# A change to a kernel

A Trainium2 kernel in Tile. Each change is traced through the code before it is run; then its result is given, and at the end why.

## The inputs

From the reference program:

~~~python
D_MODEL = 1024
BATCH = 1
SEQ = 512
DEPTH = 1
DEC_BATCH = 8
DEC_SEQ = 8
PAST_LEN = 4096
PAGE_SIZE = 128
CHUNK = 128
GM_WIDTH = D_MODEL
GM_GROUPS = 8
GM_GROUP_DIM = GM_WIDTH // GM_GROUPS
RET_HEADS = 8
RET_DK = D_MODEL // RET_HEADS
RET_DV = 2 * RET_DK
RET_QK = RET_HEADS * RET_DK
RET_V = RET_HEADS * RET_DV
D_FF = 2816
N_MOD = 9
EPS = 1e-6
ROPE_BASE = 10000.0
IN_SIZES = (GM_WIDTH, GM_WIDTH, RET_QK, RET_QK, RET_V, RET_V, D_MODEL, D_MODEL)
IN_COLS = sum(IN_SIZES)
SPLIT_POINTS = tuple(int(s) for s in np.cumsum(IN_SIZES)[:-1])
kernel_name = "hybrid_gmlp_retention_macaron_adaln_step"
_drawn_inputs = setup_inputs
def setup_inputs(seed: int = 0) -> dict:
    key = jax.random.key(seed)
    ks = jax.random.split(key, 32)
    f32 = jnp.float32
    def nrm(k, shape, scale):
        return jax.random.normal(k, shape, f32) * scale
    def gain(k, shape):
        return 1.0 + 0.02 * jax.random.normal(k, shape, f32)
    return {
        "x_prompt": nrm(ks[0], (BATCH, SEQ, D_MODEL), 1.0),
        "x_sample": nrm(ks[1], (DEC_BATCH, DEC_SEQ, D_MODEL), 1.0),
        "state_ret": nrm(ks[2], (DEPTH, DEC_BATCH, RET_HEADS, RET_DK, RET_DV), 0.5),
        "c_prompt": nrm(ks[3], (BATCH, D_MODEL), 1.0),
        "c_sample": nrm(ks[4], (DEC_BATCH, D_MODEL), 1.0),
        "w_ada": nrm(ks[5], (DEPTH, D_MODEL, N_MOD * D_MODEL), 0.5 * D_MODEL ** -0.5),
        "b_ada": nrm(ks[6], (DEPTH, N_MOD * D_MODEL), 0.01),
        "n1_g": gain(ks[7], (DEPTH, D_MODEL)),
        "w1_gate": nrm(ks[8], (DEPTH, D_MODEL, D_FF), D_MODEL ** -0.5),
        "w1_up": nrm(ks[9], (DEPTH, D_MODEL, D_FF), D_MODEL ** -0.5),
        "w1_down": nrm(ks[10], (DEPTH, D_FF, D_MODEL), D_FF ** -0.5),
        "nm_g": gain(ks[11], (DEPTH, D_MODEL)),
        "w_in": nrm(ks[12], (DEPTH, D_MODEL, IN_COLS), D_MODEL ** -0.5),
        "gm_ln_g": gain(ks[13], (DEPTH, GM_WIDTH)),
        "gm_ln_b": nrm(ks[14], (DEPTH, GM_WIDTH), 0.01),
        "gm_ws": nrm(ks[15], (DEPTH, GM_GROUPS, CHUNK, CHUNK), CHUNK ** -0.5),
        "gm_bs": gain(ks[16], (DEPTH, GM_GROUPS, CHUNK)),
        "w_a": nrm(ks[17], (DEPTH, GM_WIDTH, D_MODEL), GM_WIDTH ** -0.5),
        "w_b": nrm(ks[18], (DEPTH, RET_V, D_MODEL), RET_V ** -0.5),
        "w_o": nrm(ks[19], (DEPTH, D_MODEL, D_MODEL), D_MODEL ** -0.5),
        "n2_g": gain(ks[20], (DEPTH, D_MODEL)),
        "w2_gate": nrm(ks[21], (DEPTH, D_MODEL, D_FF), D_MODEL ** -0.5),
        "w2_up": nrm(ks[22], (DEPTH, D_MODEL, D_FF), D_MODEL ** -0.5),
        "w2_down": nrm(ks[23], (DEPTH, D_FF, D_MODEL), D_FF ** -0.5),
        "final_g": gain(ks[24], (D_MODEL,)),
    }
def setup_inputs(seed=0):
    import zlib
    import numpy as np
    out = dict(_drawn_inputs(seed))
    spreads = {}
    factors = {'n1_g': 8.0,
     'gm_ln_g': 20.668,
     'gm_ln_b': 43.274,
     'gm_bs': 172.276,
     'n2_g': 23.904,
     'final_g': 23.395,
     'w_b': 3.228}
    for name, (base, spread) in spreads.items():
        noise = np.random.default_rng([zlib.crc32(name.encode()), seed]).standard_normal(out[name].shape)
        drawn = base * np.exp(spread * noise) if base else spread * noise
        out[name] = __import__('jax').numpy.asarray(drawn.astype(out[name].dtype))
    for name, factor in factors.items():
        out[name] = (out[name] * factor).astype(out[name].dtype)
    return out
~~~

## The kernel

This version passes the check below. Parts that the changes do not touch are left out, as marked.

~~~python
from contextlib import ExitStack
import concourse.bass as bass
import concourse.tile as tile
from concourse import bass_utils, mybir
from concourse.masks import make_identity
from concourse._compat import with_exitstack
F32 = mybir.dt.float32
F32R = mybir.dt.float32r
AF = mybir.ActivationFunctionType
ALU = mybir.AluOpType
PSUM = bass.MemoryType.PSUM
DRAM = bass.MemoryType.DRAM
P = 128
D = 1024
KC = D // P
NP = 512
NB = 8
LS = 8
NS = NB * LS
T = NP + NS
H = T // 2
FF = 2816
FC = FF // P
HEADS = 8
DV = 256
EPS = 1e-6
NT = 5
# ... lines 28 to 42 stand in the diff
    count = [0]
# ... lines 44 to 65 stand in the diff
    def load_w(src, k0, kc, c0, cols, eng=None):
        return split_w(load_raw(src, k0, kc, c0, cols), eng)
    def split(hi, lo, src):
        ACT.copy(out=hi, in_=src)
        DVE.tensor_tensor(out=lo, in0=src, in1=hi.bitcast(F32), op=ALU.subtract)
    class Chained:
        def __init__(self, eng):
            self.eng, self.on, self.last = eng, False, None
# ... lines 74 to 90 left out
    side = []
    def start(gen, delay=0.0):
        side.append([gen, delay])
        return gen
    def tick(us):
        for s in list(side):
            s[1] -= us
            while s in side and s[1] <= 0:
                try:
                    s[1] += next(s[0])
                except StopIteration:
                    side.remove(s)
    def finish(*gens):
        for s in list(side):
            if not gens or s[0] in gens:
                for _ in s[0]:
                    pass
# ... lines 108 to 114 stand in the diff
    ones = cst.tile([P, P], F32, name="ones")
    POOL.memset(ones, 1.0)
    onesr = cst.tile([P, P], F32R, name="onesr")
    POOL.tensor_copy(out=onesr, in_=ones)
    epsT = cst.tile([P, 1], F32, name="epsT")
    POOL.memset(epsT, EPS)
# ... lines 121 to 129 stand in the diff
    ss = cst.tile([P, 2, NT], F32, name="ss")
    POOL.memset(ss, 1.0)
# ... lines 132 to 138 stand in the diff
    ACT.on = True
    ACT.activation(out=c9, in_=c9, func=AF.Silu)
    psc = bank()
    for k in range(KC):
        PE.transpose(psc[:, k * 9:(k + 1) * 9], in_=c9[:, k, :], identity=ident[0:9, 0:9])
    DVE.tensor_copy(out=cs[:, :, 0:9], in_=psc[:, 0:72].rearrange("p (k c) -> p k c", c=9))
    def ada_mm(ps, k, w):
        g = k % 4
        PE.matmul(
# ... lines 148 to 154 stand in the diff
        for j in range(4):
            PE.transpose(p2[:, j * P:(j + 1) * P], in_=M[:, j * P:(j + 1) * P], identity=ident)
        t = tp.tile([P, 4, 9], F32, tag="m", name=nm("m"), bufs=2)
        DVE.tensor_reduce(
            out=t, in_=p2.rearrange("p (j g x) -> p j x g", j=4, g=4)[:, :, 0:9, :],
            axis=mybir.AxisListType.X, op=ALU.add,
        )
        DVE.tensor_tensor(out=dst, in0=t if len(dst.shape) == 3 else t.rearrange("p (m j) c -> p m j c", m=2),
# ... lines 163 to 181 stand in the diff
        yield pause
# ... lines 183 to 189 stand in the diff
                    :, 0:2, p * 256:(p + 1) * 256],
            )
            ws.append(w)
        yield 0.0
        ps = bank()
        for k in range(KC):
# ... lines 196 to 200 left out
    def ada_rest(strips, pause):
        for s in strips:
            yield from ada_strip(s, pause)
# ... lines 204 to 211 left out
    def scaled(idx, f):
        t = cst.tile([P, KC, 9], F32, name=nm("gate"))
        DVE.tensor_scalar(out=t, in0=mT[:, idx * 8:(idx + 1) * 8, :], scalar1=f, scalar2=None, op0=ALU.mult)
        return t
    def bl(ap):
        return ap.rearrange("p (b l) -> p b l", l=LS)
    def bc(ap):
        return ap.unsqueeze(2).broadcast_to([P, NB, LS])
    class Norm:
        def __init__(self, eng=POOL):
            self.n = [0, 0]
            self.eng = eng
# ... lines 224 to 230 stand in the diff
            else:
                t = half()
                ACT.activation(out=t, in_=x[:, HALF[h]], func=AF.Square)
                (DVE if self.n[h] == KC - 1 else self.eng).tensor_tensor(
                    out=self.acc[h], in0=self.acc[h], in1=t, op=ALU.add
                )
            self.n[h] += 1
        def rstd(self, h):
            ps = bank()
            PE.matmul(ps[:, :H], lhsT=ones, rhs=self.acc[h], start=True, stop=True)
            return rsqrt(ps[:, :H], D, H)
# ... lines 242 to 245 left out
        DVE.scalar_tensor_tensor(out=t, in0=r, scalar=-0.5 / n, in1=r, op0=ALU.mult, op1=ALU.mult)
        DVE.scalar_tensor_tensor(out=t, in0=src, scalar=n * EPS, in1=t, op0=ALU.add, op1=ALU.mult)
        DVE.scalar_tensor_tensor(out=r, in0=t, scalar=1.5, in1=r, op0=ALU.add, op1=ALU.mult)
        return r
    def modulate(xs, c, h, r, g, sh, xa=None):
        w = H if h == 0 else NP - H
        o = h * H
        hh, hl = X[c]
        if xa is None:
            t = half()
            DVE.scalar_tensor_tensor(
                out=t[:, :w], in0=xs[c][:, o:o + w], scalar=g[:, c, 0:1], in1=r[:, :w], op0=ALU.mult, op1=ALU.mult
            )
        else:
            t = xa
            POOL.tensor_tensor(out=t[:, :w], in0=t[:, :w], in1=r[:, :w], op=ALU.mult)
        b = mT[:, sh * 8 + c, 0:1]
        ACT.activation(out=hh[:, o:o + w], in_=t[:, :w], func=AF.Identity, bias=b)
        DVE.scalar_tensor_tensor(
            out=hl[:, o:o + w], in0=t[:, :w], scalar=b, in1=hh[:, o:o + w].bitcast(F32),
            op0=ALU.add, op1=ALU.subtract,
# ... lines 267 to 273 stand in the diff
        for m, op in ((g[:, c0:c1, 1:9], ALU.mult), (mT[:, sh * 8 + c0:sh * 8 + c1, 1:9], ALU.add)):
            DVE.tensor_tensor(out=u4, in0=u4, in1=m.unsqueeze(3).broadcast_to([P, n, NB, LS]), op=op)
        hi, lo = XX[:, 0, c0:c1, NP:T], XX[:, 1, c0:c1, NP:T]
        ACT.copy(out=hi, in_=u)
        DVE.tensor_tensor(out=lo, in0=u, in1=hi.bitcast(F32), op=ALU.subtract)
        if hs is not None:
            ACT.copy(out=hs[:, c0:c1, 0:NS], in_=u)
            ACT.copy(out=hs[:, c0:c1, NS:P], in_=lo.bitcast(F32))
    def resid(x, ps, c, h, g):
        w = H if h == 0 else NP - H
        o = h * H
        DVE.scalar_tensor_tensor(
# ... lines 286 to 292 stand in the diff
        ps = bank() if ps is None else ps
        wh, wl = w
        for k in ks or range(kc):
            xh, xl = X[k]
            for z, (s, m) in enumerate(((wh, xh), (wh, xl), (wl, xh))):
                PE.matmul(
                    ps[:, :H], lhsT=s[:, k, c0:c0 + P], rhs=m[:, HALF[h]],
                    start=k == 0 and z == 0, stop=k == kc - 1 and z == 2,
                )
        return ps
    def block(ws, h, ks=range(KC), banks=None):
        banks = [bank() for _ in ws] if banks is None else banks
        for k in ks:
            for w, ps in zip(ws, banks):
                proj(w, X, h, ks=[k], ps=ps)
            tick(len(ws) * cost(1))
        return banks
    def warm(func):
        t = tp.tile([P, 1], F32, tag="rf", name=nm("warm"), bufs=5)
        ACT.activation(out=t, in_=epsT, func=func)
    def cost(kc):
# ... lines 314 to 319 stand in the diff
        w = H if h == 0 else NP - H
        xa = {}
        ACT.on = True
        for c in range(KC - 2, KC):
            xa[c] = half()
            ACT.activation(
                out=xa[c][:, :w], in_=xs[c][:, h * H:h * H + w], func=AF.Copy, scale=g()[:, c, 0:1]
            )
        for c in range(KC):
            modulate(xs, c, h, r, g(), sh, xa.get(c))
            if h == 1 and c in (0, SG - 1):
                modulate_samples(xs, c and SG, SG if c == 0 else KC, r, g(), sh, hs)
        ACT.on = False
        yield 0.0
    def memo(f):
        kept = []
        def get():
            if not kept:
# ... lines 338 to 401 stand in the diff
            ACT.activation(
                out=XX[0:m, 0, 6 + i, 0:512], in_=xtok[n, i], func=AF.Square, accum_out=ss[0:m, i, n:n + 1]
            )
    psS = bank()
    for c in range(KC):
        ps = bank()
        for n in range(4):
            PE.transpose(
                ps[:, n * P:(n + 1) * P], in_=xtok[n, c // 4][:, (c % 4) * P:(c % 4 + 1) * P], identity=ident
            )
        PE.transpose(
            psS[:, c * NS:(c + 1) * NS], in_=xtok[4, c // 4][:, (c % 4) * P:(c % 4 + 1) * P],
# ... lines 414 to 420 stand in the diff
    DVE.scalar_tensor_tensor(out=t5, in0=r5, scalar=-0.5 / D, in1=r5, op0=ALU.mult, op1=ALU.mult)
# ... lines 422 to 428 stand in the diff
        DVE.tensor_scalar(out=dg[0:m, 0:m], in0=ident[0:m, 0:m], scalar1=r5[0:m, n:n + 1], scalar2=None, op0=ALU.mult)
        if n % 4 == 0:
            ps = bank()
        PE.matmul(ps[:, n % 4 * P:n % 4 * P + m], lhsT=ones[0:m, :], rhs=dg[0:m, 0:m], start=True, stop=True)
        if n >= 3:
            ACT.copy(out=rowr[:, (n // 4) * NP:n * P + m], in_=ps[:, 0:n % 4 * P + m])
    r1 = [rowr[:, HALF[h]] for h in range(2)]
# ... lines 436 to 441 stand in the diff
        c0, c1 = 2 * p, 2 * p + 2
        DVE.scalar_tensor_tensor(
# ... lines 444 to 484 stand in the diff
    def rotary(ps, dst, h):
        t1, t2 = half(), half()
        DVE.tensor_tensor(out=t1, in0=ps[:, :H], in1=rope[:, 0, HALF[h]], op=ALU.mult)
        DVE.tensor_tensor(out=t2[0:64], in0=ps[64:128, :H], in1=rope[64:128, 1, HALF[h]], op=ALU.mult)
        DVE.tensor_tensor(out=t2[64:128], in0=ps[0:64, :H], in1=rope[0:64, 1, HALF[h]], op=ALU.mult)
        POOL.tensor_tensor(out=dst[:, HALF[h]], in0=t1, in1=t2, op=ALU.add)
    lg = [1.0 - 2.0 ** (-5 - i) for i in range(HEADS)]
    def project(hd):
# ... lines 493 to 495 left out
        wg = [load_w(win, 0, KC, RG0 + hd * DV + e * P, P, eng if e == 0 else DVE) for e in range(2)]
        q, k = slot([P, T]), slot([P, T])
        rg = [slot([P, T]) for _ in range(2)]
        ws = (wq, wk, wg[0], wg[1])
        def done(i, h, ps, us=cost(KC)):
            if i < 2:
                rotary(ps, (q, k)[i], h)
            else:
                ACT.activation(out=rg[i - 2][:, HALF[h]], in_=ps[:, :H], func=AF.Silu)
            tick(us)
        if hd == 0:
            for h in range(2):
                for i, ps in enumerate(block(ws[:3], h)):
# ... lines 509 to 516 stand in the diff
            for i in range(4):
                for h in range(2):
                    done(i, h, proj(ws[i], X, h))
        wv = [load_w(win, 4 * i, 4, RV0 + hd * DV, DV) for i in range(2)]
        rv = [slot([P, 2, DV]), slot([P, 2, DV])]
        rt = rts[0]
        rvs = rt.tile([P, DV], F32, tag="rvs", name=nm("rvs"), bufs=2)
        for n in range(4):
            ps = bank()
            i = 0
            for kk in range(KC):
                wh, wl = (w[:, kk % 4, :] for w in wv[kk // 4])
                xh, xl = (x[:, n * P:(n + 1) * P] for x in X[kk])
# ... lines 530 to 534 left out
        ps = bank()
        i = 0
        for kk in range(KC):
# ... lines 538 to 541 left out
        ACT.copy(out=sw[0:NS, :DV], in_=ps[NS:P, :DV])
        ACT.copy(out=sw[NS:P, :DV], in_=ps[0:NS, :DV])
        DVE.tensor_tensor(out=rvs, in0=ps[:, :DV], in1=sw[:, :DV], op=ALU.add)
        tick(16 * 0.109)
        return q, k, rg, rv, rvs
    def core(hd, q, k, rg, rv, rvs, OB):
        rt, selI = rts
# ... lines 549 to 555 left out
        ps = bank()
# ... lines 557 to 564 left out
        ps = bank()
        PE.matmul(ps[0:NS, 0:NS], lhsT=k[:, NP:T], rhs=q[:, NP:T], start=True, stop=True)
        scs = rt.tile([NS, NS], F32, tag="scs", name=nm("scs"), bufs=2)
        DVE.tensor_tensor(out=scs, in0=ps[0:NS, 0:NS], in1=hc[0:NS, P:P + NS], op=ALU.mult)
# ... lines 569 to 578 left out
        ps = bank()
# ... lines 580 to 591 left out
        ps = bank()
# ... lines 593 to 597 left out
        ACT.copy(out=vx, in_=rvs.unsqueeze(1).broadcast_to([P, 2, DV]))
# ... lines 599 to 613 left out
        S = []
# ... lines 615 to 617 left out
            t = rt.tile([P, DV], F32, tag="S", name=nm("S"), bufs=4)
# ... lines 619 to 637 left out
        ACT.copy(out=oi, in_=pi[:, 0:P])
# ... lines 639 to 641 left out
        for e in range(2):
            ps = bank()
            ins = [PE.matmul(ps[:, 0:NS], lhsT=rvs[0:NS, e * P:(e + 1) * P], rhs=scs, start=True, stop=False,
                             skip_group_check=True)]
# ... lines 646 to 666 left out
        DVE.tensor_tensor(out=sq[0], in0=sq[0], in1=sq[1], op=ALU.add)
        sqr = [slot([P, T], F32R) for _ in range(2)]
        split(sqr[0], sqr[1], sq[0])
        for j in range(4):
# ... lines 671 to 675 left out
            s2 = S0[j].rearrange("p b e -> p (b e)")
# ... lines 677 to 681 left out
        for _ in range(2):
# ... lines 683 to 719 left out
    def values(i):
        ws = [load_w(win, 2 * kk, 2, V0 + i * 512, 512) for kk in range(4)]
        for n in range(NT):
            ps = bank()
            for kx in range(KC):
                w = ws[kx // 2]
                if n < 4:
                    xh, xl = (x[:, n * P:(n + 1) * P] for x in X[kx])
# ... lines 728 to 743 left out
            v[n, i] = t
            tick(24 * 0.216)
    values(0)
    values(1)
    finish(prev[0])
# ... lines 749 to 755 stand in the diff
    nc.sync.dma_start(out=wraw, in_=a["gm_wsT"])
    ws8 = gp.tile([NS, 8, LS], F32, name="ws8")
    for b in range(NB):
        nc.sync.dma_start(out=ws8[b * LS:(b + 1) * LS], in_=a["gm_wsT"][0:LS, :, 0:LS])
    bs = gp.tile([P, 8, P], F32, name="bs")
# ... lines 761 to 771 left out
        DVE.bn_aggr(out=mv[0:m, n, :], in_=stats[0:m, n])
    DVE.tensor_scalar(out=var, in0=mv[:, :, 1], scalar1=EPS, scalar2=None, op0=ALU.add)
    I32 = mybir.dt.int32
    DVE.tensor_scalar(out=t5.bitcast(I32), in0=var.bitcast(I32), scalar1=1, scalar2=None, op0=ALU.logical_shift_right)
# ... lines 776 to 778 left out
    for _ in range(4):
        DVE.scalar_tensor_tensor(out=t5, in0=rs, scalar=-0.5, in1=rs, op0=ALU.mult, op1=ALU.mult)
        DVE.tensor_tensor(out=t5, in0=t5, in1=var, op=ALU.mult)
        DVE.scalar_tensor_tensor(out=rs, in0=t5, scalar=1.5, in1=rs, op0=ALU.add, op1=ALU.mult)
    DVE.tensor_tensor(out=wraw, in0=wraw, in1=gmc[:, 0:P].unsqueeze(1).broadcast_to([P, 8, P]), op=ALU.mult)
# ... lines 784 to 808 left out
    def gate_u(g):
        wu = load_w(win, 0, KC, U0 + g * P, P)
# ... lines 811 to 824 left out
    def mix(g):
        gs = slice(g % 4 * P, (g % 4 + 1) * P)
        ps = bank()
# ... lines 828 to 831 left out
        p2 = bank()
# ... lines 833 to 842 left out
        POOL.tensor_tensor(out=t, in0=t, in1=us[g], op=ALU.mult)
# ... lines 844 to 854 left out
        if g + AHEAD < 8:
            gate_u(g + AHEAD)
        else:
            gate_b(g + AHEAD - 7)
    for c in range(4, KC):
# ... lines 860 to 873 stand in the diff
            tick(cost(KC))
    for pr in ([0], [1], [2], [3], [4], [5], [6, 7]):
        W = {c: load_w(a["w_a"][0], 0, KC, c * P, P) for c in pr}
        for h in range(2):
            for c in pr:
                ps = proj(W[c], OA, h)
                t = half()
                DVE.tensor_tensor(out=t, in0=ps[:, :H], in1=sa[c][:, HALF[h]], op=ALU.mult)
# ... lines 882 to 900 stand in the diff
    def tok_part(n, cs):
        m = P if n < 4 else NS
        for c in cs:
            if c % 4 == 0:
                tok[n, c // 4] = bank()
# ... lines 906 to 908 left out
    def tok_end(n):
        m = P if n < 4 else NS
        cl = slice(n * P, n * P + m)
        ps = bank()
        PE.matmul(ps[0:m, 0:2], lhsT=n4.all[:, cl], rhs=ones[:, 0:2], start=True, stop=True)
        r = tp.tile([m, 1], F32, tag="rf", name=nm("rf"), bufs=5)
        t = tp.tile([m, 1], F32, tag="tf", name=nm("tf"), bufs=5)
        ACT.activation(out=r, in_=ps[0:m, 0:1], func=AF.Abs_reciprocal_sqrt, scale=1.0 / D, bias=epsT[0:m])
        DVE.scalar_tensor_tensor(out=t, in0=r, scalar=-0.5 / D, in1=r, op0=ALU.mult, op1=ALU.mult)
# ... lines 918 to 925 stand in the diff
                DVE.tensor_scalar(out=y, in0=tok[n, i][0:m], scalar1=r, scalar2=None, op0=ALU.mult)
            nc.sync.dma_start(out=dst[:, i * 512:(i + 1) * 512], in_=y)
    def early_tokens():
        for n in range(2):
            tok_part(n, range(KC))
            tok_end(n)
            yield 0.0
    def after2(c, h):
        n4.add(xs[c], h)
        ACT.activation(out=xs[c][:, HALF[h]], in_=xs[c][:, HALF[h]], func=AF.Copy, scale=vec[:, 96 + c:97 + c])
        if c == KC - 1 and h == 0:
            start(early_tokens(), 5.0)
# ... lines 938 to 949 stand in the diff
    ("y_sample", (NB, LS, D)),
    ("ret_state_prompt", (1, 1, HEADS, P, DV)),
    ("ret_state_sample", (1, NB, HEADS, P, DV)),
    ("gmlp_v_sample", (1, NB, LS, D)),
]
_PLAIN = ["x_prompt", "x_sample", "state_ret", "w_ada", "w1_gate", "w1_up", "w1_down",
          "w_in", "gm_ln_g", "gm_ln_b", "gm_bs", "w_a", "w_b", "w_o", "w2_gate", "w2_up", "w2_down"]
def shape_constants():
# ... lines 958 to 962 left out
    rope = np.zeros((P, 2, T), f32)
# ... lines 964 to 968 left out
    scale = P ** -0.5
# ... lines 970 to 974 left out
        same = (j[None, :] // LS) == (j[:, None] // LS)
# ... lines 976 to 990 left out
def arrays_of(inputs):
    import numpy as np
    arrays = {n: np.ascontiguousarray(inputs[n]) for n in _PLAIN}
    parts = [np.asarray(inputs[n]).reshape(-1, P) for n in ("b_ada", "n1_g", "nm_g", "n2_g", "final_g")]
# ... lines 995 to 1009 left out
    for name, shape in _OUTS:
# ... lines 1011 to 1015 left out
~~~

## The check

Each version is built for the chip and then run in the instruction-level simulator with its race detector on. The run must end, and the outputs must be finite and agree with the reference within bounds. A version can fail by a data race, a semaphore race, a deadlock, NaN or inf, wrong values, a read of memory that it has not written, or a refusal by the build. The simulator fills memory that was never written with NaN and refuses most reads of bytes that still belong to an earlier tile. Tile gives a tile its slot at its first write; tiles of one tag take their slots in the order in which the code first writes them, while other ready work may be reordered; a deadlock over slots is found when the kernel is built. The race detector takes semaphore waits and drains, with what follows from them, as order. Queue order serves between TensorE's matmuls and transposes, except in the row-tile case below; on another engine it does not order a compute instruction's write after an earlier compute instruction's read, whatever the distance. It also counts as data races, when nothing orders them, two engines on one PSUM bank and 32-partition quadrant, reads included; two matmuls from different row tiles of one tiling mode into one bank and quadrant; and two Pool instructions in which different Q7 cores both read or both write the same 16 partitions, the cores being counted from each operand's start partition. A wait on an engine's compute instruction covers its earlier compute instructions. Most reads of SBUF or PSUM bytes last written under another tensor's name are refused, padding included.

## Change 1, to the kernel above

~~~diff
--- before.py
+++ after.py
@@ -28,15 +28,15 @@
 SG = 3
 WRAW = 5
 WHL = 5
-NSLOT = 30
+NSLOT = 28
+FSLOT = 12
+GROUPS = (4, 6, 6, 6)
 HALF = (slice(0, H), slice(H, T))
 @with_exitstack
 def layer_kernel(ctx: ExitStack, tc: tile.TileContext, a):
     nc = tc.nc
     PE, DVE, POOL = nc.tensor, nc.vector, nc.gpsimd
     cst = ctx.enter_context(tc.tile_pool(name="cst", bufs=1))
-    wp = ctx.enter_context(tc.tile_pool(name="wp", bufs=1))
-    sl = ctx.enter_context(tc.tile_pool(name="sl", bufs=1))
     tp = ctx.enter_context(tc.tile_pool(name="tp", bufs=1))
     pp = ctx.enter_context(tc.tile_pool(name="pp", bufs=8, space=PSUM))
     dr = ctx.enter_context(tc.tile_pool(name="dr", bufs=1, space=DRAM))
@@ -44,22 +44,26 @@
     def nm(s):
         count[0] += 1
         return f"{s}_{count[0]}"
+    now = {}
+    def pool(stack, name, side="left"):
+        return stack.enter_context(tc.tile_pool(name=nm(name), bufs=1, side=side, reuse_waits="tile"))
     def slot(shape, dt=F32):
-        return sl.tile(shape, dt, tag="c", name=nm("c"), bufs=NSLOT)
+        return now["sl"].tile(shape, dt, tag="c", name=nm("c"), bufs=now["slots"])
     def half(dt=F32, w=H):
         return tp.tile([P, w], dt, tag="h", name=nm("h"), bufs=7)
     def bank():
         return pp.tile([P, 512], F32, tag="ps", name=nm("ps"), bufs=8)
     def load_raw(src, k0, kc, c0, cols):
-        raw = wp.tile([P, kc, cols], F32, tag="wraw", name=nm("wraw"), bufs=WRAW)
+        raw = now["raw"].tile([P, kc, cols], F32, tag="wraw", name=nm("wraw"), bufs=now["raws"])
         nc.sync.dma_start(
             out=raw, in_=src[k0 * P:(k0 + kc) * P, c0:c0 + cols].rearrange("(k p) c -> p k c", p=P)
         )
         return raw
+    def high_low(shape):
+        t = now["hl"].tile([P, 2] + shape, F32R, tag="whl", name=nm("whl"), bufs=WHL)
+        return t[:, 0], t[:, 1]
     def split_w(raw, eng=None):
-        kc, cols = raw.shape[1:]
-        hi = wp.tile([P, kc, cols], F32R, tag="whi", name=nm("whi"), bufs=WHL)
-        lo = wp.tile([P, kc, cols], F32R, tag="wlo", name=nm("wlo"), bufs=WHL)
+        hi, lo = high_low(list(raw.shape[1:]))
         ACT.copy(out=hi, in_=raw)
         (eng or DVE).tensor_tensor(out=lo, in0=raw, in1=hi.bitcast(F32), op=ALU.subtract)
         return hi, lo
@@ -108,7 +112,16 @@
                 side.remove(s)
     vec = cst.tile([P, 104], F32, name="vec")
     nc.sync.dma_start(out=vec, in_=a["vec"])
-    c9 = wp.tile([9, KC, P], F32, tag="wraw", name="c9", bufs=WRAW)
+    ffn1 = ExitStack()
+    sreg, xreg, hreg, greg = ExitStack(), ExitStack(), ExitStack(), ExitStack()
+    hs = pool(sreg, "hs", "right").tile([P, KC, P], F32R, name="hs")
+    xp = pool(xreg, "xp", "right")
+    xs = [xp.tile([P, T], F32, name=nm("x1")) for _ in range(KC)]
+    early = pool(hreg, "early", "right")
+    now["raw"] = pool(ffn1, "raw")
+    XS1 = pool(ffn1, "xs1").tile([P, 2, 3, 4, H], F32R, name="xs1")
+    first = pool(greg, "first")
+    c9 = early.tile([9, KC, P], F32, name="c9")
     nc.sync.dma_start(out=c9, in_=a["c"].rearrange("r (k p) -> r k p", p=P))
     ident = cst.tile([P, P], F32, name="ident")
     make_identity(nc, ident)
@@ -121,9 +134,6 @@
     mT = cst.tile([P, 72, 9], F32, name="mT")
     XX = cst.tile([P, 2, KC, T], F32R, name="XX")
     X = [(XX[:, 0, k, :], XX[:, 1, k, :]) for k in range(KC)]
-    qdS = cst.tile([P, 2, 160], F32, name="qdS")
-    POOL.memset(qdS, 0.0)
-    rope = cst.tile([P, 2, T], F32, name="rope")
     cs = cst.tile([P, KC, 32], F32, name="cs")
     POOL.memset(cs, 0.0)
     xtok = {}
@@ -132,7 +142,7 @@
     for i in range(2):
         for n in range(NT):
             rows = P if n < 4 else NS
-            t = slot([rows, 512])
+            t = first.tile([rows, 512], F32, name=nm("xt"))
             src = a["x_prompt"][0, n * P:(n + 1) * P] if n < 4 else a["x_sample"].rearrange("b l d -> (b l) d")
             nc.sync.dma_start(out=t, in_=src[:, i * 512:(i + 1) * 512])
             xtok[n, i] = t
@@ -148,7 +158,7 @@
             ps[32 * g:32 * g + 32], lhsT=cs[:, k, :], rhs=w, start=k < 4, stop=k >= 4, tile_position=(0, 32 * g)
         )
     def ada_end(ps, dst, bias):
-        M = slot([P, 512])
+        M = now["M"]()
         ACT.copy(out=M, in_=ps)
         yield 4.0
         p2 = bank()
@@ -163,19 +173,13 @@
                           in1=bias, op=ALU.add)
     def ada_strip(s, pause=0.0):
         ps = bank()
-        for kk in range(2):
-            ws = []
-            for i in range(2):
-                raw = wp.tile([P, 2, 512], F32, tag="wraw", name=nm("wraw"), bufs=WRAW)
-                k0 = 4 * kk + 2 * i
-                nc.sync.dma_start(
-                    out=raw,
-                    in_=a["w_ada"][0, k0 * P:(k0 + 2) * P, s * 512:(s + 1) * 512].rearrange("(k p) c -> p k c", p=P),
-                )
-                ws.append(raw)
-            for g in range(4):
-                ada_mm(ps, 4 * kk + g, ws[g // 2][:, g % 2, :])
+        for k in range(0, KC, 2):
+            ws = [now["ada"]() for _ in range(2)]
+            for i, w in enumerate(ws):
+                nc.sync.dma_start(out=w, in_=a["w_ada"][0, (k + i) * P:(k + i + 1) * P, s * 512:(s + 1) * 512])
             yield pause
+            for i, w in enumerate(ws):
+                ada_mm(ps, k + i, w)
         yield from ada_end(
             ps, mT[:, 4 * s:4 * s + 4, :], vec[:, 4 * s:4 * s + 4].unsqueeze(2).broadcast_to([P, 4, 9])
         )
@@ -183,7 +187,7 @@
     def ada_first(p):
         ws = []
         for k in range(KC):
-            w = slot([P, 512])
+            w = early.tile([P, 512], F32, tag="w", name=nm("w"), bufs=16)
             nc.sync.dma_start(
                 out=w.rearrange("p (m c) -> p m c", m=2),
                 in_=a["w_ada"][0, k * P:(k + 1) * P, :].rearrange("p (m c) -> p m c", m=9)[
@@ -224,7 +228,7 @@
             self.all = None
         def add(self, x, h):
             if self.all is None:
-                self.all = slot([P, T])
+                self.all = tp.tile([P, T], F32, tag="all", name=nm("all"), bufs=1)
                 self.acc = [self.all[:, HALF[i]] for i in range(2)]
             if self.n[h] == 0:
                 ACT.activation(out=self.acc[h], in_=x[:, HALF[h]], func=AF.Square)
@@ -267,7 +271,7 @@
         )
     def modulate_samples(xs, c0, c1, r, g, sh, hs=None):
         n = c1 - c0
-        u = slot([P, n, NS])
+        u = tp.tile([P, n, NS], F32, tag="u", name=nm("u"), bufs=1)
         for c in range(c0, c1):
             POOL.tensor_tensor(out=u[:, c - c0], in0=xs[c][:, NP:T], in1=r[:, NP - H:H], op=ALU.mult)
         u4 = u.rearrange("p c (b l) -> p c b l", l=LS)
@@ -286,7 +290,7 @@
             out=x[:, o:o + w], in0=ps[:, :w], scalar=g[:, c, 0:1], in1=x[:, o:o + w], op0=ALU.mult, op1=ALU.add
         )
         if h == 1:
-            u = tp.tile([P, NS], F32, tag="s", name=nm("s"), bufs=4)
+            u = tp.tile([P, NS], F32, tag="s", name=nm("s"), bufs=3)
             DVE.tensor_tensor(out=bl(u), in0=bl(ps[:, w:H]), in1=bc(g[:, c, 1:9]), op=ALU.mult)
             POOL.tensor_tensor(out=x[:, NP:T], in0=x[:, NP:T], in1=u, op=ALU.add)
     def proj(w, X, h, kc=KC, c0=0, ks=None, ps=None):
@@ -314,6 +318,7 @@
         return kc * 3 * 0.1225
     LAST = [(0, 0), (0, 1), (1, 0), (1, 1), (2, 0), (2, 1), (3, 0), (3, 1),
             (4, 0), (5, 0), (6, 0), (7, 0), (4, 1), (5, 1), (6, 1), (7, 1)]
+    LAST3 = [(c, h) for c in range(5) for h in range(2)] + [(c, h) for h in range(2) for c in range(5, 8)]
     PLAIN = [(c, h) for c in range(KC) for h in range(2)]
     def norm_gen(norm, xs, h, g, sh, hs=None):
         r = norm.rstd(h)
@@ -338,64 +343,276 @@
                 kept.append(f())
             return kept[0]
         return get
-    def ffn(xs, wg, wu, wd, gate, on_x, early=None):
-        f0 = 0
-        for gi, n in enumerate((8, 6, 8)):
-            G = {}
-            def act(i, h, pg, pu, pay=1):
-                s, g = half(), half()
-                ACT.activation(out=s, in_=pg[:, :H], func=AF.Silu)
-                if pu is None:
-                    tick(pay * cost(KC))
-                    pu = proj(W[i][1], X, h)
-                    pay = 1
-                DVE.tensor_tensor(out=g, in0=pu[:, :H], in1=s, op=ALU.mult)
-                split(G[i][0][:, HALF[h]], G[i][1][:, HALF[h]], g)
-                tick(pay * cost(KC))
-            W = {}
-            if gi == 0:
-                if early:
-                    ws = early[0]
+    XT = XX.rearrange("p z k t -> p z (k t)").rearrange("p z (o j t) -> p z o j t", o=4, j=4)
+    def operands(XS1):
+        ops = {n: (XS1[:, 0, i], XS1[:, 1, i]) for i, n in enumerate(("N11", "B21", "B22"))}
+        ops.update({n: (XT[:, 0, i], XT[:, 1, i]) for i, n in enumerate(("N1", "T2", "N3", "N4"))})
+        return ops
+    def split_x(op, j0, j1, src, neg=False):
+        hi, lo = op[0][:, j0:j1], op[1][:, j0:j1]
+        if neg:
+            ACT.activation(out=hi, in_=src, func=AF.Copy, scale=-1.0)
+            DVE.scalar_tensor_tensor(
+                out=lo, in0=src, scalar=-1.0, in1=hi.bitcast(F32), op0=ALU.mult, op1=ALU.subtract
+            )
+        else:
+            ACT.copy(out=hi, in_=src)
+            DVE.tensor_tensor(out=lo, in0=src, in1=hi.bitcast(F32), op=ALU.subtract)
+    def h_rows(xs, h, r, g, sh, hb, c0, c1):
+        w = H if h == 0 else NP - H
+        o = h * H
+        for c in range(c0, c1):
+            t = half()
+            DVE.scalar_tensor_tensor(
+                out=t[:, :w], in0=xs[c][:, o:o + w], scalar=g[:, c, 0:1], in1=r[:, :w], op0=ALU.mult, op1=ALU.mult
+            )
+            ACT.activation(out=hb[:, c, o:o + w], in_=t[:, :w], func=AF.Identity, bias=mT[:, sh * 8 + c, 0:1])
+    def h_samples(xs, r, g, sh, hb, c0, c1):
+        u = hb[:, c0:c1, NP:T]
+        for c in range(c0, c1):
+            POOL.tensor_tensor(out=hb[:, c, NP:T], in0=xs[c][:, NP:T], in1=r[:, NP - H:H], op=ALU.mult)
+        u4 = u.rearrange("p c (b l) -> p c b l", l=LS)
+        for m, op in ((g[:, c0:c1, 1:9], ALU.mult), (mT[:, sh * 8 + c0:sh * 8 + c1, 1:9], ALU.add)):
+            DVE.tensor_tensor(
+                out=u4, in0=u4, in1=m.unsqueeze(3).broadcast_to([P, c1 - c0, NB, LS]), op=op
+            )
+    def x_combos(ops, hb, hbp, j0, j1, only=None):
+        b11, b12 = hb[:, j0:j1, 0:H], hb[:, j0:j1, H:T]
+        b21, b22 = hb[:, 4 + j0:4 + j1, 0:H], hb[:, 4 + j0:4 + j1, H:T]
+        def combo(name, p, q, op):
+            t = hbp.tile([P, 2, H], F32, tag="tx", name=nm("tx"), bufs=3)[:, 0:j1 - j0]
+            DVE.tensor_tensor(out=t, in0=p, in1=q, op=op)
+            split_x(ops[name], j0, j1, t)
+            return t
+        if only != 1:
+            n1 = combo("N1", b11, b12, ALU.subtract)
+        if only != 0:
+            t2 = hbp.tile([P, 2, H], F32, tag="tx", name=nm("tx"), bufs=3)[:, 0:j1 - j0]
+            DVE.tensor_tensor(out=t2, in0=b22, in1=b12, op=ALU.subtract)
+            DVE.tensor_tensor(out=t2, in0=t2, in1=b11, op=ALU.add)
+            split_x(ops["T2"], j0, j1, t2)
+            split_x(ops["B22"], j0, j1, b22)
+            combo("N3", b12, b22, ALU.subtract)
+            combo("N4", b21, t2, ALU.subtract)
+    def ffn_norm(norm, xs, h, g, sh, hb, hbp, XS1):
+        ops = operands(XS1)
+        r = norm.rstd(h)
+        if h == 0:
+            for c in (0, 2):
+                h_rows(xs, 0, r, g(), sh, hb, c, c + 2)
+                split_x(ops["N11"], c, c + 2, hb[:, c:c + 2, 0:H], True)
+            for c in (4, 6):
+                h_rows(xs, 0, r, g(), sh, hb, c, c + 2)
+                split_x(ops["B21"], c - 4, c - 2, hb[:, c:c + 2, 0:H])
+        else:
+            h_rows(xs, 1, r, g(), sh, hb, 0, 4)
+            h_samples(xs, r, g(), sh, hb, 0, 4)
+            for j in (0, 2):
+                x_combos(ops, hb, hbp, j, j + 2, 0)
+            h_rows(xs, 1, r, g(), sh, hb, 4, 8)
+            h_samples(xs, r, g(), sh, hb, 4, 8)
+            for j in (0, 2):
+                x_combos(ops, hb, hbp, j, j + 2, 1)
+        yield 0.0
+    def prod(ps, w, x, fresh):
+        (wh, wl), (xh, xl) = w, x
+        for j in range(4):
+            for z, (s, m) in enumerate(((wh, xh), (wh, xl), (wl, xh))):
+                PE.matmul(
+                    ps[:, :H], lhsT=s[:, j * P:(j + 1) * P], rhs=m[:, j, :],
+                    start=fresh and j == 0 and z == 0, stop=j == 3 and z == 2, skip_group_check=True,
+                )
+        tick(cost(4))
+    def snap(ps, t=None):
+        if t is None:
+            t = now["raw"].tile([P, H], F32, tag="sn", name=nm("sn"), bufs=3)
+        ACT.copy(out=t, in_=ps[:, :H])
+        return t
+    def raw8(shape):
+        return now["raw"].tile([P] + shape, F32, tag="wraw", name=nm("wraw"), bufs=2)
+    class Pair:
+        def __init__(self, wg, wu, f):
+            self.raw = raw8([2, KC, P])
+            for i, src in enumerate((wg, wu)):
+                nc.sync.dma_start(
+                    out=self.raw[:, i], in_=src[:, f * P:(f + 1) * P].rearrange("(k p) c -> p k c", p=P)
+                )
+            self.q = self.raw.rearrange("p m (z k) c -> p (m z) (k c)", z=2)
+            self.w = {}
+        def put(self, names, src):
+            n = len(names)
+            hl = now["hl"].tile([P, 2, n, 512], F32R, tag="whl", name=nm("whl"), bufs=4)
+            ACT.copy(out=hl[:, 0], in_=src)
+            DVE.tensor_tensor(out=hl[:, 1], in0=src, in1=hl[:, 0].bitcast(F32), op=ALU.subtract)
+            for i, m in enumerate(names):
+                self.w[m] = (hl[:, 0, i], hl[:, 1, i])
+        def split1(self):
+            self.put(("a11", "a12"), self.q[:, 0:2])
+        def split2(self):
+            q = self.q
+            S = self.S = now["raw"].tile([P, 2, 512], F32, tag="sum", name=nm("sum"), bufs=1)
+            DVE.tensor_tensor(
+                out=S, in0=q[:, 2:3].broadcast_to([P, 2, 512]), in1=q[:, 0:4:3], op=ALU.add
+            )
+            self.put(("s3", "s1"), S)
+        def split3(self):
+            q, S = self.q, self.S
+            DVE.tensor_tensor(out=S[:, 0], in0=S[:, 1], in1=q[:, 0], op=ALU.add)
+            DVE.tensor_tensor(out=S[:, 1], in0=S[:, 0], in1=q[:, 1], op=ALU.add)
+            self.put(("s2", "s4"), S)
+        def split4(self):
+            self.put(("a22",), self.q[:, 3:4])
+        def p1(self, ops):
+            self.A = bank()
+            prod(self.A, self.w["a11"], ops["N11"], True)
+            self.s1 = snap(self.A)
+        def p2(self, ops):
+            self.C = bank()
+            prod(self.C, self.w["a12"], ops["B21"], True)
+        def e2(self):
+            self.g = now["sl"].tile([P, T], F32, tag="g", name=nm("g"), bufs=2)
+            g = self.g[:, HALF[0]]
+            DVE.tensor_tensor(out=g, in0=self.C[:, :H], in1=self.s1, op=ALU.subtract)
+            ACT.activation(out=g, in_=g, func=AF.Silu)
+        def p5(self, ops):
+            self.D = bank()
+            prod(self.D, self.w["s1"], ops["N1"], True)
+            self.s5 = snap(self.D)
+        def p6(self, ops, t=None):
+            prod(self.A, self.w["s2"], ops["T2"], False)
+            self.s2 = snap(self.A, t)
+        def p3(self, ops):
+            prod(self.D, self.w["s4"], ops["B22"], False)
+            g = self.g[:, HALF[1]]
+            DVE.tensor_tensor(out=g, in0=self.D[:, :H], in1=self.s2, op=ALU.subtract)
+            ACT.activation(out=g, in_=g, func=AF.Silu)
+        def p7(self, ops):
+            prod(self.A, self.w["s3"], ops["N3"], False)
+            self.t = half()
+            DVE.tensor_tensor(out=self.t, in0=self.A[:, :H], in1=self.s5, op=ALU.subtract)
+        def e7(self):
+            g = self.g[:, HALF[1]]
+            DVE.tensor_tensor(out=g, in0=g, in1=self.t, op=ALU.mult)
+        def p4(self, ops):
+            prod(self.A, self.w["a22"], ops["N4"], False)
+            g = self.g[:, HALF[0]]
+            DVE.tensor_tensor(out=g, in0=self.A[:, :H], in1=g, op=ALU.mult)
+            self.G = slot([P, T], F32R), slot([P, T], F32R)
+            split(self.G[0], self.G[1], self.g)
+    def early_splits(p0, p1):
+        p0.split1()
+        p1.split1()
+        p0.split2()
+        p0.split3()
+    class Down:
+        def __init__(self, wd, f0, n, home):
+            self.wd, self.f0, self.n, self.home = wd, f0, n, home
+            self.raw, self.w = {}, {}
+        def __getitem__(self, c):
+            if c not in self.w:
+                n = self.n
+                if c // 2 not in self.raw:
+                    t = self.raw[c // 2] = raw8([n, 2, P])
+                    nc.sync.dma_start(
+                        out=t, in_=self.wd[self.f0 * P:(self.f0 + n) * P, c // 2 * 256:c // 2 * 256 + 256].rearrange(
+                            "(k p) (c m) -> p k c m", p=P, m=P)
+                    )
+                hl = self.home(c, [P, 2, n, P])
+                src = self.raw[c // 2][:, :, c % 2]
+                ACT.copy(out=hl[:, 0], in_=src)
+                DVE.tensor_tensor(out=hl[:, 1], in0=src, in1=hl[:, 0].bitcast(F32), op=ALU.subtract)
+                self.w[c] = hl[:, 0], hl[:, 1]
+            return self.w[c]
+    def home_wd(c, shape):
+        return now["hl"].tile(shape, F32R, tag="wd", name=nm("wd"), bufs=2)
+    def home_whl(c, shape):
+        return now["hl"].tile(shape, F32R, tag="whl", name=nm("whl"), bufs=4)
+    def ffn(xs, wg, wu, wd, gate, on_x, XS1, greg, first=None, ready=lambda i: None):
+        ops = operands(XS1)
+        ends = [sum(GROUPS[:i + 1]) for i in range(len(GROUPS))]
+        def down(gi, G):
+            n, last = GROUPS[gi], gi == len(GROUPS) - 1
+            f0 = ends[gi] - n
+            if last:
+                warm(AF.Abs_reciprocal_sqrt)
+            W = Down(wd, f0, n, home_whl if last else home_wd)
+            order = LAST if last else PLAIN
+            held = {}
+            if last:
+                for c, h in order[:3]:
+                    held[c, h] = proj(W[c], G, h, kc=n, ks=range(n - 1))
+            for c, h in order:
+                if (c, h) in held:
+                    ps = proj(W[c], G, h, kc=n, ks=[n - 1], ps=held[c, h])
                 else:
-                    ws = [load_w(src, 0, KC, f * P, P, POOL) for f, src in ((0, wg), (0, wu), (1, wg))]
-                W[1] = ws[2], load_w(wu, 0, KC, P, P)
-                for i in range(2):
-                    G[i] = slot([P, T], F32R), slot([P, T], F32R)
-                for h in range(2):
-                    b = early[1][h] if early else block(ws, h)
-                    if early and h == 1:
-                        block(ws, 1, range(6, KC), b)
-                    act(0, h, b[0], b[1], 0)
-                    act(1, h, b[2], None, 0)
-            ACT.on = False
-            for i in range(2 if gi == 0 else 0, n):
-                f = f0 + i
-                W[i] = load_w(wg, 0, KC, f * P, P), load_w(wu, 0, KC, f * P, P)
-                G[i] = slot([P, T], F32R), slot([P, T], F32R)
-                for h in range(2):
-                    act(i, h, proj(W[i][0], X, h), None)
-            if gi == 2:
-                warm(AF.Abs_reciprocal_sqrt)
-            W = {}
-            for c, h in LAST if gi == 2 else PLAIN:
-                if c not in W:
-                    W[c] = load_w(wd, f0, n, c * P, P)
-                ps = proj(W[c], G, h, kc=n)
+                    ps = proj(W[c], G, h, kc=n)
                 resid(xs[c], ps, c, h, gate())
-                if gi == 2:
+                if last:
                     on_x(c, h)
                 tick(cost(n))
-            f0 += n
-    reg = ExitStack()
-    xp = reg.enter_context(tc.tile_pool(name="xp", bufs=1))
-    xs = [xp.tile([P, T], F32, name=nm("x1")) for _ in range(KC)]
+        p = dict(enumerate(first or [Pair(wg, wu, i) for i in range(2)]))
+        if not first:
+            early_splits(p[0], p[1])
+        for i in range(2):
+            p[i].p1(ops)
+        ready(0)
+        for i in range(2):
+            p[i].p2(ops)
+        norms = [s[0] for s in side if s[0].__name__ == "ffn_norm"]
+        if norms:
+            finish(*norms)
+        greg.close()
+        now["sl"], now["slots"] = pool(greg, "slf"), FSLOT
+        ACT.on = False
+        p[1].split2()
+        p[1].split3()
+        for i in range(2):
+            p[i].e2()
+        for i in range(2):
+            p[i].p5(ops)
+        for i in range(2):
+            p[i].p6(ops, half())
+        for i in range(2):
+            p[i].p7(ops)
+        p[0].split4()
+        for i in range(2):
+            p[i].p3(ops)
+            p[i].e7()
+        p[1].split4()
+        G = []
+        todo = [0, 1]
+        for i in range(2, FC + 1):
+            if i < FC:
+                p[i] = Pair(wg, wu, i)
+                p[i].split1()
+                p[i].split2()
+                p[i].split3()
+                p[i].split4()
+                p[i].p1(ops)
+                p[i].p2(ops)
+                p[i].e2()
+            for k in todo:
+                p[k].p4(ops)
+                G.append(p[k].G)
+            todo = [i]
+            if i < FC:
+                p[i].p5(ops)
+                p[i].p6(ops)
+            if i in ends:
+                down(ends.index(i), G)
+                G = []
+            if i < FC:
+                p[i].p3(ops)
+                p[i].p7(ops)
+                p[i].e7()
     parts = [ada_first(p) for p in range(4)]
-    early_w = [(0, a["w1_gate"]), (0, a["w1_up"]), (1, a["w1_gate"])]
-    raws = [load_raw(early_w[0][1][0], 0, KC, 0, P)]
+    now["M"] = lambda: early.tile([P, 512], F32, tag="M", name=nm("M"), bufs=2)
     next(parts[0])
-    raws += [load_raw(src[0], 0, KC, f * P, P) for f, src in early_w[1:]]
-    for p in range(1, 4):
+    pairs = [Pair(a["w1_gate"][0], a["w1_up"][0], 0)]
+    for p in range(1, 3):
         next(parts[p])
+    pairs.append(Pair(a["w1_gate"][0], a["w1_up"][0], 1))
+    next(parts[3])
     for i in range(2):
         for n in range(NT):
             m = P if n < 4 else NS
@@ -414,7 +631,6 @@
             identity=ident[0:NS, 0:NS],
         )
         DVE.tensor_copy(out=xs[c][:, 0:NP], in_=ps)
-    ws = [split_w(raws[0], POOL)]
     s5, r5, t5 = (tp.tile([P, NT], F32, tag=f"n{i}", name=f"n{i}", bufs=1) for i in range(3))
     DVE.tensor_tensor(out=s5, in0=ss[:, 0], in1=ss[:, 1], op=ALU.add)
     ACT.activation(out=r5, in_=s5, func=AF.Abs_reciprocal_sqrt, scale=1.0 / D, bias=epsT)
@@ -422,7 +638,7 @@
     DVE.scalar_tensor_tensor(out=t5, in0=s5, scalar=D * EPS, in1=t5, op0=ALU.add, op1=ALU.mult)
     DVE.scalar_tensor_tensor(out=r5, in0=t5, scalar=1.5, in1=r5, op0=ALU.add, op1=ALU.mult)
     next(parts[0])
-    rowr = slot([P, T])
+    rowr = tp.tile([P, T], F32, tag="all", name="rowr", bufs=1)
     for n in range(NT):
         m = P if n < 4 else NS
         dg = half(w=P)
@@ -436,6 +652,10 @@
     for c in range(KC):
         DVE.tensor_copy(out=xs[c][:, NP:T], in_=psS[:, c * NS:(c + 1) * NS])
     a1 = cst.tile([P, KC, 9], F32, name="a1")
+    greg.close()
+    hb_pool = pool(greg, "hb")
+    hb = hb_pool.tile([P, KC, T], F32, name="hb")
+    ops1 = operands(XS1)
     def first_h(p):
         for _ in parts[p]:
             pass
@@ -444,41 +664,63 @@
             out=a1[:, c0:c1], in0=mT[:, 8 + c0:8 + c1, :], scalar=1.0,
             in1=vec[:, 72 + c0:72 + c1].unsqueeze(2).broadcast_to([P, 2, 9]), op0=ALU.add, op1=ALU.mult,
         )
-        for h in range(2):
-            if h == 1:
-                modulate_samples(xs, c0, c1, r1[1], a1, 0)
-            for c in range(c0, c1):
-                modulate(xs, c, h, r1[h], a1, 0)
-    ws += [split_w(raws[1], DVE), split_w(raws[2], POOL)]
+        h_rows(xs, 0, r1[0], a1, 0, hb, c0, c1)
+        if p < 2:
+            split_x(ops1["N11"], c0, c1, hb[:, c0:c1, 0:H], True)
+        else:
+            split_x(ops1["B21"], c0 - 4, c1 - 4, hb[:, c0:c1, 0:H])
+        h_rows(xs, 1, r1[1], a1, 0, hb, c0, c1)
+        h_samples(xs, r1[1], a1, 0, hb, c0, c1)
+        if p < 2:
+            x_combos(ops1, hb, hb_pool, c0, c1, 0)
+        else:
+            x_combos(ops1, hb, hb_pool, c0 - 4, c1 - 4, 1)
     first_h(0)
-    banks = [None, None]
-    for p in range(4):
-        banks[0] = block(ws, 0, [2 * p], banks[0])
-        if p < 3:
-            next(parts[p + 1])
-        banks[0] = block(ws, 0, [2 * p + 1], banks[0])
-        if p < 3:
-            first_h(p + 1)
-            banks[1] = block(ws, 1, range(2 * p, 2 * p + 2), banks[1])
-    early = ws, banks
-    rest = start(ada_rest(range(4, 18), 5.0), 8.0)
+    next(parts[1])
+    first_h(1)
+    next(parts[2])
+    first_h(2)
+    now["M"] = lambda: hb_pool.tile([P, 2, H], F32, tag="tx", name=nm("tx"), bufs=3).rearrange(
+        "p a b -> p (a b)")[:, 0:512]
+    next(parts[3])
+    hreg.close()
+    now["hl"] = pool(hreg, "hl", "right")
+    early_splits(*pairs)
+    def ready(i):
+        if i == 0:
+            first_h(3)
+    now["ada"] = lambda: now["raw"].tile([P, 512], F32, tag="ada", name=nm("ada"), bufs=2)
     x1d = dr.tile([P, KC, T], F32, name="x1d")
     n2 = Norm()
     a2 = memo(lambda: gain(4, 1))
-    hs = tp.tile([P, KC, P], F32R, tag="hs", name="hs", bufs=1)
     def after1(c, h):
         n2.add(xs[c], h)
         if h == 1:
             nc.sync.dma_start(out=x1d[:, c, :], in_=xs[c])
         if c == 0 and h == 0:
             finish(rest)
-            POOL.memset(rope[:, :, 0:1], 0.0)
-            nc.sync.dma_start(out=rope, in_=a["rope"])
         if c == KC - 1:
             start(norm_gen(n2, xs, h, a2, 3, hs), 5.0 if h == 0 else 9.0)
-    ffn(xs, a["w1_gate"][0], a["w1_up"][0], a["w1_down"][0], memo(lambda: scaled(2, 0.5)), after1, early)
+    now["M"] = now["ada"]
+    rest = ada_rest(range(4, 10), 8.0)
+    start(rest, 30.0)
+    ffn(xs, a["w1_gate"][0], a["w1_up"][0], a["w1_down"][0], memo(lambda: scaled(2, 0.5)), after1, XS1, greg,
+        pairs, ready)
+    greg.close()
+    ffn1.close()
+    hreg.close()
     win = a["w_in"][0]
     U0, V0, Q0, K0, RV0, RG0, GA0, GB0 = 0, 1024, 2048, 3072, 4096, 6144, 8192, 9216
+    tok_pools = ExitStack()
+    now["raw"], now["raws"] = pool(tok_pools, "wp"), WRAW
+    now["hl"] = now["raw"]
+    tk = pool(tok_pools, "tk")
+    now["sl"], now["slots"] = pool(tok_pools, "slt"), NSLOT
+    now["ada"] = now["M"] = lambda: slot([P, 512])
+    qdS = tk.tile([P, 2, 160], F32, name="qdS")
+    POOL.memset(qdS, 0.0)
+    rope = tk.tile([P, 2, T], F32, name="rope")
+    nc.sync.dma_start(out=rope, in_=a["rope"])
     acc = [slot([P, T]) for _ in range(KC)]
     st = ExitStack()
     rts = []
@@ -509,8 +751,9 @@
                     done(i, h, ps, 0)
                 done(3, h, proj(ws[3], X, h))
             finish()
-            reg.close()
-            rts.append(st.enter_context(tc.tile_pool(name="rt", bufs=1)))
+            xreg.close()
+            rts.append(pool(st, "rt", "right"))
+            start(ada_rest(range(10, 18), 20.0), 20.0)
             rts.append(rts[0].tile([P, 2, NS], F32, name="selI"))
             nc.sync.dma_start(out=rts[1], in_=a["selI"])
         else:
@@ -749,7 +992,8 @@
     out_b(HEADS - 1, prev[1])
     st.close()
     st = ExitStack()
-    gp = st.enter_context(tc.tile_pool(name="gp", bufs=1))
+    sreg.close()
+    gp = pool(st, "gp", "right")
     gmc = gp.tile([P, P + NS], F32, name="gmc")
     nc.sync.dma_start(out=gmc, in_=a["gmc"])
     wraw = gp.tile([P, 8, P], F32, name="gws")
@@ -860,14 +1104,15 @@
         gate_b(c)
     st.close()
     st = ExitStack()
-    xp = st.enter_context(tc.tile_pool(name="xp2", bufs=1))
+    xp = pool(st, "xp2", "right")
     xs = [xp.tile([P, T], F32, name=nm("x2")) for _ in range(KC)]
     for c in range(KC):
         nc.sync.dma_start(out=xs[c], in_=x1d[:, c, :])
     sa = []
+    more = pool(tok_pools, "more")
     for c in range(KC):
         w = load_w(win, 0, KC, GA0 + c * P, P)
-        sa.append(slot([P, T]))
+        sa.append(more.tile([P, T], F32, name=nm("sa")) if c >= 6 else slot([P, T]))
         for h in range(2):
             ps = proj(w, X, h)
             ACT.activation(out=sa[c][:, HALF[h]], in_=ps[:, :H], func=AF.Sigmoid)
@@ -882,19 +1127,27 @@
                 DVE.tensor_tensor(out=t, in0=t, in1=acc[c][:, HALF[h]], op=ALU.add)
                 split(X[c][0][:, HALF[h]], X[c][1][:, HALF[h]], t)
                 tick(cost(KC))
+    finish()
+    tok_pools.close()
+    ffn2 = ExitStack()
+    hreg, greg = ExitStack(), ExitStack()
+    now["raw"] = pool(ffn2, "raw")
+    now["hl"] = pool(hreg, "hl", "right")
+    XS1 = pool(ffn2, "xs1").tile([P, 2, 3, 4, H], F32R, name="xs1")
+    hb_pool = pool(greg, "hb")
+    hb = hb_pool.tile([P, KC, T], F32, name="hb")
     n3 = Norm()
     a3 = memo(lambda: gain(7, 2))
     g2 = mT[:, 40:48, :]
-    W = {}
+    Wo = Down(a["w_o"][0], 0, KC, lambda c, shape: (
+        hb_pool.tile(shape, F32R, tag="wo", name=nm("wo"), bufs=1) if c % 3 == 2 else home_wd(c, shape)))
     warm(AF.Abs_reciprocal_sqrt)
-    for c, h in LAST:
-        if c not in W:
-            W[c] = load_w(a["w_o"][0], 0, KC, c * P, P)
-        ps = proj(W[c], X, h)
+    for c, h in LAST3:
+        ps = proj(Wo[c], X, h)
         resid(xs[c], ps, c, h, g2)
         n3.add(xs[c], h)
         if c == KC - 1:
-            start(norm_gen(n3, xs, h, a3, 6), 5.0 if h == 0 else 9.0)
+            start(ffn_norm(n3, xs, h, a3, 6, hb, hb_pool, XS1), 5.0)
         tick(cost(KC))
     n4 = Norm()
     tok = {}
@@ -918,8 +1171,12 @@
         DVE.scalar_tensor_tensor(out=t, in0=ps[0:m, 0:1], scalar=D * EPS, in1=t, op0=ALU.add, op1=ALU.mult)
         DVE.scalar_tensor_tensor(out=r, in0=t, scalar=1.5, in1=r, op0=ALU.add, op1=ALU.mult)
         dst = a["y_prompt"][0, cl] if n < 4 else a["y_sample"].rearrange("b l d -> (b l) d")
+        if n == 2:
+            out = now["raw"].tile([P, 2, 512], F32, tag="sum", name=nm("sum"), bufs=1)
+        else:
+            out = raw8([2, 512])
         for i in range(2):
-            y = slot([m, 512])
+            y = out[0:m, i]
             if i == 0:
                 ACT.activation(out=y, in_=tok[n, i][0:m], func=AF.Copy, scale=r)
             else:
@@ -938,12 +1195,15 @@
         if h == 1 and c in (5, 6):
             for n in range(2, NT):
                 tok_part(n, range(5) if c == 5 else (5,))
-    ffn(xs, a["w2_gate"][0], a["w2_up"][0], a["w2_down"][0], memo(lambda: scaled(8, 0.5)), after2)
+    ffn(xs, a["w2_gate"][0], a["w2_up"][0], a["w2_down"][0], memo(lambda: scaled(8, 0.5)), after2, XS1, greg)
     finish()
     for n in range(2, NT):
         tok_part(n, (6, 7))
     for n in range(2, NT):
         tok_end(n)
+    greg.close()
+    ffn2.close()
+    hreg.close()
     st.close()
 _OUTS = [
     ("y_prompt", (1, NP, D)),
~~~

### Trace

1. The hunks, in the order of the diff.
- Constants: `NSLOT` 30→28, `FSLOT = 12`, `GROUPS = (4, 6, 6, 6)`. Pools `wp` and `sl` become entries of `now`.
- `load_raw`, `high_low`, `split_w`: tags `wraw` and `whl` (high and low parts in one tile).
- Prologue: pools `hs`, `xp`, `early`, `hl` on the right; `raw`, `xs1`, `first`, `hb`, `slf` on the left. `qdS` and `rope` move to `tk`.
- `ada_end`, `ada_strip`, `ada_first`: M comes from `now["M"]`, strip weights from tag `ada` (2), first weights from tag `w` (16).
- `Norm.all` and `rowr` share tag `all` (1). The samples' `u` is its own tag. Tag `s` goes 4→3.
- `ffn`: seven half-size products per pair, banks A, C, D, tags `sn`, `sum`, `g`, `whl` (4), `wraw` (2), `wd` (2).
- Main line: `first_h`, `ready`, `rest` now strips 4 to 9 with pause 8.0 and delay 30.0; strips 10 to 17 start later.
- Token phase: pools `rt`, `gp`, `xp2` on the right, `more` on the left.
- w_o phase: `Down`, `LAST3`, `ffn_norm`. Final outputs go into `raw8` or `sum`.

2. Algebra of the seven products. `q` is `(m z)`, so index 0 is gate with K half 0 (a11), 1 is gate/half 1 (a12), 2 is up/half 0 (a21), 3 is up/half 1 (a22). `in1=q[:, 0:4:3]` gives S[0]=a21+a11 (s3) and S[1]=a21+a22 (s1). Then s2=s1+a11 and s4=s2+a12.
- Bank A after `p1` is -a11·B11, and `C - s1` is a12·B21+a11·B11, the gate for half 0.
- After `p6`, A = U2 = -a11·B11+s2·(B22-B12+B11). D = s1·(B11-B12)+s4·B22. D-U2 is the gate for half 1: the B11 terms are s1-s2+a11=0, the B12 terms -s1+s2=a11, the B22 terms s4-s2=a12. Right.
- `p7` adds s3·(B12-B22); minus s5 the B12 terms are -s2+s3+s1=a21, the B22 terms s2-s3=a22, the B11 terms -a11+s2-s1=0. Right.
- `p4` adds a22·(B21-T2): B11 gives -a11+s2-a22=a21, B21 gives a22, and B12 and B22 cancel. Right.

3. PSUM state. Can `start=fresh` on A lose the sum? Only `p1` and `p5` pass True, each for a bank of its own. The Trainium skill's PSUM page says a matmul without the first flag adds where the bit is set, and that ScalarE and VectorE accesses do not alter the bits. The `snap` reads therefore leave the chain intact.

4. Views. `XX` holds 8·576=4608 elements per z, and 4608/16=288=H, so `XT` gives four operands of [4, 288]. `XS1` gives the other three. `rhs=m[:, j, :]` is 288 wide, under 512.

5. Tag `whl`, 4 slots. Tiles p0.1, p1.1, p0.2, p0.3 fill it. p1.2 and p1.3 take the slots that p1/p2 of both pairs free. p0.4 follows p0's `p5` and `p7`; p1.4 can take the slot that p1's `p5` and `p7` free. For i=2, `split3` and `split4` wait for slots such as those of p0.4 and p1.4, whose readers `p[0].p4` and `p[1].p4` come later in the code. Is that a cycle? Those matmuls need only bank A, `N4` and their own a22, none of which depends on `p[2].split3`, so they are ready work that can be scheduled first. For a middle trip three slots are free and the fourth can come from `p[i-1].p4` likewise. No cycle.

6. Tags `w` and `tx`. Four parts write 32 tiles into 16 slots; parts 2 and 3 wait for the matmuls of parts 0 and 1, which need nothing from them. Part 3's M takes one of 3 `tx` slots and is read at the start of `first_h(3)`, before its combos. Fine.

7. Space during `ffn` 1, bytes per partition. Left: raw 16384+3456+4096+4096=28032, xs1 27648, slf 27648+4608=32256. Right: hs 4096, xs 18432, hl 32768+12288=45056. Sum 155520. Constants about 43968 (XX 36864, mT 2592, the rest small), tp about 13150. Total about 212640 against about 208 KiB. It is close, and some small tiles are unprinted, so the total cannot be finished; the printed lines do not exceed the limit.

8. Who writes what `ffn` 1 reads? N11 j 0..3 comes from `first_h(0)` and `first_h(1)`, before `p1`. B21 j 2,3 comes from `first_h(3)` through `ready(0)`, before `p2`. Good.

9. `mT`. `ada_first` reads the columns `:, 0:2` of nine, so it fills mT 0..15. The gate of `ffn` 1 is `memo(lambda: scaled(2, 0.5))`, which reads `mT[:, 16:24, :]`. Those come from strips 4 and 5, that is from `rest`. Is `rest` emitted that far when `gate()` is first called?
- The first call is `resid(xs[c], ps, c, h, gate())` in `down(0, G)`, at i=4.
- Ticks before it are one `cost(4)`=4·3·0.1225=1.47 per `prod`. Products: the pairs 0 and 1 give 12; i=2 gives 8; i=3 gives 7; i=4 gives p1, p2, p4, p5, p6 = 5. Total 32, or 47.04.
- `start(rest, 30.0)`: the first `next` is at about 30 and yields 8.0; the next at about 38, then at about 46, each yielding 8.0. At 47.04 strip 4 has loads for k=4,5 and matmuls only for k 0..3. `ada_end` of strip 4 has not begun and strip 5 has not started. Two strips would need about 30+2·(32+4)=102.
- Does anything force it? `finish(*norms)` takes only generators named `ffn_norm`, and there is none here. `finish(rest)` is in `after1`, called only `if last`, at i=22. `proj` has no tick.

10. Does anything else write mT 16..23? `mT = cst.tile(...)` is followed by no memset in the printed lines, and `cst` is the first pool, never reused. The `tensor_scalar` in `scaled` therefore reads bytes with no earlier write in program order. Tile's dependencies come from earlier accesses, so the later strip can only be ordered after that read. The memo would also keep the bad tile for all four groups.

11. Other places. `ffn` 2: the `ffn_norm` for half 0 starts at (7,0) with delay 5 and is emitted after the tick of (5,1). The half 1 one is emitted within the first two `p1` products (2.06-2·1.47<0), before `p5`. Strips 10 to 17 are emitted in the token phase, ending with `finish()` before the w_o loop. These hold.

12. Weighing. The algebra, the accumulation and the slot rings hold; space is tight but unproven either way. The read of mT 16..23 before its strips is fixed by trace-time counts, so it occurs on every schedule. The forecast is a read of never-written memory at the first `scaled(2, 0.5)`.

Verdict before the run: it reads memory that it has not written, or goes out of bounds (chance of passing: 6 in 100).

### Result

The version deadlocked.

~~~text
DeadlockException: Deadlock detected!
Tile ps_2641_18396 (needed by I-18397, InstMatmult from kernel.py::1166) is waiting for a slot of tag 'ps' of pool 'pp' (bufs=8); all of that tag's slots are held by ps_2633_18365, ps_2634_18370, ps_2635_18372, ps_2636_18377, ps_2637_18379, ps_2638_18384, ps_2639_18386, ps_2640_18391.
If the tiles on a line above must be live at the same time, raise bufs= for their tag or give some of them another tag.
  line 1272, in kernel: with _tile.TileContext(nc) as tc:
~~~

## Trying a fix

Line 1166 is the matmul in `tok_end`. The eight holders, by their number gaps, are `tok[2..4, 0..1]` (gaps 5, 2) and `tok[0, 0..1]` (5, 5), so `tok_end(0)` asks for a ninth bank before it can release any. `early_tokens` starts at (7,0) with delay 5.0. With 8-tile groups, cost 2.94, it ran after (4,1). `GROUPS` makes the cost 2.205: 0.59 remains after (4,1), and `after2(5, 1)` takes six banks first. It must run before (5,1), with eight banks unchanged.

A second slip in emission times is step 9's: `mT` 16 to 23 must be written within 47.04. Each strip has five pauses, the last after its result, so strip 5 ends at 30 + 44 + 36 = 110. `rest` needs an earlier, denser start.

~~~diff
--- before.py
+++ after.py
@@ -703,6 +703,6 @@
             start(norm_gen(n2, xs, h, a2, 3, hs), 5.0 if h == 0 else 9.0)
     now["M"] = now["ada"]
-    rest = ada_rest(range(4, 10), 8.0)
-    start(rest, 30.0)
+    rest = ada_rest(range(4, 10), 3.0)
+    start(rest, 4.0)
     ffn(xs, a["w1_gate"][0], a["w1_up"][0], a["w1_down"][0], memo(lambda: scaled(2, 0.5)), after1, XS1, greg,
         pairs, ready)
@@ -1192,5 +1192,5 @@
         ACT.activation(out=xs[c][:, HALF[h]], in_=xs[c][:, HALF[h]], func=AF.Copy, scale=vec[:, 96 + c:97 + c])
         if c == KC - 1 and h == 0:
-            start(early_tokens(), 5.0)
+            start(early_tokens(), 4.0)
         if h == 1 and c in (5, 6):
             for n in range(2, NT):
~~~

After (4,1) the delay stands at 4 - 4.41 = -0.41, so both early tokens are emitted and can free their banks before the six are taken. Strip 5 ends at 4 + 19 + 16 = 39, reached by the 27th product, before `down(0, G)`. The strips now overlap pairs 0 and 1 and hold one or two more banks there, which the counts allow. The simulator had not run before, so another hidden fault is the main risk. Chance of passing: 66 in 100.

The patched version passed the check.

The run confirms the bank order: the patch cures the deadlock by moving where `early_tokens` is emitted. The `mT` hunk was not run alone, so that fault rests on the count; the patched version was not run on a chip. It gives up some of the spread of strips 4 to 9 over the first `ffn`. Both cures depend on delay constants; for the second fault, finishing strips 4 and 5 in the `scaled(2, 0.5)` memo would not.

## Why change 1 failed

Tiles of one tag are first written in code order, and a bank is free only after its last use, so a request whose own result must come before any holder's release cannot be served. A generator's place in that order is fixed by its delay and the ticks; the 8-wide last group had kept it ahead of the long-held tiles.

The second rule: a read is ordered only after writes emitted before it. Before the change, an earlier `rest` and an 8-wide first group put strips 4 and 5 ahead of their reader.

On a chip. The build stops while the instructions are being ordered, so no program exists and nothing reaches a chip.

The trace in hindsight. No step followed the banks of `early_tokens`, `tok_part` or `tok_end`. Step 11 recounted the `ffn_norm` delays of the second feed-forward part and closed with "These hold", and step 12 said "the slot rings hold", though the `ps` ring of 8 had not been counted there. Step 3 says that only `p1` and `p5` pass True; `p2` passes it too, but for bank C of its own, so no sum on bank A is lost.

Step 9's count of 32 products stands, with the third `next` of `rest` falling exactly at 47.04. Its "102" for two strips leaves out the `yield pause` that closes strip 4; the result of strip 5 comes at 110, which makes the gap wider. That second fault follows from the code but was never run, because the build stopped first. Step 12 ranked it first because the bank deadlock had not been found.

To carry over. When a change alters a generator's delay or pauses, or the number, cost or order of the ticks, replay every delayed generator against the new ticks: count the slots, PSUM banks included, that are held where each one now fires, and check that what it writes is emitted before its first reader.
